# A change to a kernel

A Trainium2 kernel in raw Bass. Each change is traced through the code before it is run; then its result is given, and at the end why.

## The inputs

From the reference program:

~~~python
D_MODEL = 1024
BATCH = 1
SEQ = 512
DEPTH = 2
CONV_WIDTH = 3
HEAD_DIM = 64
N_HEADS = D_MODEL // HEAD_DIM
N_KV_GROUPS = 4
HEADS_PER_GROUP = N_HEADS // N_KV_GROUPS
N_BRANCH = 3
N_KV_SLOTS = 2 * N_BRANCH
CMP_BLOCK = 32
CMP_STRIDE = 16
CMP_HIDDEN = 256
SLC_BLOCK = 64
N_SELECT = 16
WINDOW = 512
Q_BLOCK = 128
FORCE_BONUS = 1000.0
ROPE_THETA = 10000.0
N_GROUPS = 4
EXPERTS_PER_GROUP = 8
N_EXPERTS = N_GROUPS * EXPERTS_PER_GROUP
TOP_K_INNER = 2
D_EXPERT = D_MODEL // 2
DISPATCH_ROWS = 256
RMS_EPS = 1e-6
kernel_name = 'hybrid_shortconv_nsa_hmoe'
_drawn_inputs = setup_inputs
def setup_inputs(seed: int = 0) -> dict:
    key = jax.random.key(seed)
    ks = iter(jax.random.split(key, 32))
    f32 = jnp.float32
    def nrm(shape, scale):
        return jax.random.normal(next(ks), shape, f32) * scale
    d = D_MODEL
    n_a = DEPTH // 2
    n_b = DEPTH - n_a
    gd = N_KV_GROUPS * HEAD_DIM
    qd = N_HEADS * HEAD_DIM
    cin = CMP_BLOCK * HEAD_DIM
    return {
        'x': nrm((BATCH, SEQ, d), 1.0),
        'positions': jnp.tile(jnp.arange(SEQ, dtype=jnp.int32)[None, :], (BATCH, 1)),
        'norm_mix': 1.0 + nrm((DEPTH, d), 0.02),
        'norm_ffn': 1.0 + nrm((DEPTH, d), 0.02),
        'conv_w_in': nrm((n_a, d, 3 * d), d ** -0.5),
        'conv_w': nrm((n_a, CONV_WIDTH, d), CONV_WIDTH ** -0.5),
        'conv_w_out': nrm((n_a, d, d), d ** -0.5),
        'norm_kv': 1.0 + nrm((d,), 0.02),
        'w_kv': nrm((d, N_KV_SLOTS * gd), d ** -0.5),
        'cmp_pos_k': nrm((CMP_BLOCK, HEAD_DIM), 0.1),
        'cmp_w1_k': nrm((cin, CMP_HIDDEN), cin ** -0.5),
        'cmp_w2_k': nrm((CMP_HIDDEN, HEAD_DIM), CMP_HIDDEN ** -0.5),
        'cmp_pos_v': nrm((CMP_BLOCK, HEAD_DIM), 0.1),
        'cmp_w1_v': nrm((cin, CMP_HIDDEN), cin ** -0.5),
        'cmp_w2_v': nrm((CMP_HIDDEN, HEAD_DIM), CMP_HIDDEN ** -0.5),
        'attn_w_in': nrm((n_b, d, qd + N_BRANCH * N_HEADS), d ** -0.5),
        'attn_w_out': nrm((n_b, qd, d), qd ** -0.5),
        'router_group_w': nrm((DEPTH, d, N_GROUPS), d ** -0.5),
        'router_group_b': nrm((DEPTH, N_GROUPS), 0.01),
        'router_expert_w': nrm((DEPTH, d, N_EXPERTS), d ** -0.5),
        'router_expert_b': nrm((DEPTH, N_EXPERTS), 0.01),
        'expert_w_gate': nrm((DEPTH, N_EXPERTS, d, D_EXPERT), d ** -0.5),
        'expert_w_up': nrm((DEPTH, N_EXPERTS, d, D_EXPERT), d ** -0.5),
        'expert_w_down': nrm((DEPTH, N_EXPERTS, D_EXPERT, d), D_EXPERT ** -0.5),
        'norm_final': 1.0 + nrm((d,), 0.02),
    }
def setup_inputs(seed=0):
    import zlib
    import numpy as np
    out = dict(_drawn_inputs(seed))
    spreads = {}
    factors = {'norm_kv': 6.137,
     'cmp_pos_k': 6.974,
     'router_group_b': 24.514,
     'norm_final': 8.478,
     'cmp_pos_v': 6.065}
    for name, (base, spread) in spreads.items():
        noise = np.random.default_rng([zlib.crc32(name.encode()), seed]).standard_normal(out[name].shape)
        drawn = base * np.exp(spread * noise) if base else spread * noise
        out[name] = __import__('jax').numpy.asarray(drawn.astype(out[name].dtype))
    for name, factor in factors.items():
        out[name] = (out[name] * factor).astype(out[name].dtype)
    return out
~~~

## The kernel

This version passes the check below. Parts that the changes do not touch are left out, as marked.

~~~python
from contextlib import ExitStack
import concourse.bass as bass
from concourse import mybir
ALU = mybir.AluOpType
ACT = mybir.ActivationFunctionType
AX = mybir.AxisListType
F32 = mybir.dt.float32
F32R = mybir.dt.float32r
BF16 = mybir.dt.bfloat16
I32 = mybir.dt.int32
U32 = mybir.dt.uint32
P = 128
S = 512
D = 1024
NT = S // P
NK = D // P
EPS = 1e-6
NEG = -1e30
HD = 64
NH = 16
NG = 4
HPG = NH // NG
NBR = 3
CMP = 32
STRIDE = 16
NCMP = (S - CMP) // STRIDE + 1
NBLK = 32
HID = 256
# ... lines 29 to 36 left out
E = G * EPG
F = D // 2
KF = F // P
C = 64
N_OVF = 2 * S // C
# ... lines 42 to 47 stand in the diff
    def step(self, ins):
        self.n += 1
        ins.then_inc(self.sem, 1)
        self.eng.wait_ge(self.sem, self.base + self.n)
class Mem:
    pass
def program(nc, a, out):
    with ExitStack() as ctx:
        m = Mem()
        m.a, m.out = a, out
        def sb(name, shape, dt=F32):
            return ctx.enter_context(nc.sbuf_tensor(name, shape, dt))
        def sem(name):
            return ctx.enter_context(nc.semaphore(name))
# ... lines 62 to 65 left out
        m.sem = stage_sem
        m.x = sb("x_res", [P, NT, D])
        m.raw = sb("raw", [P, NPIECE, PIECE])
        m.ident = sb("ident", [P, P])
# ... lines 70 to 76 stand in the diff
        m.wts = sb("wts", [P, NT, 2])
        m.novf = sb("novf", [1, 1], I32)
        m.ovf_e = sb("ovf_e", [1, N_OVF + 1], I32)
# ... lines 80 to 104 stand in the diff
    nc.all_engine_barrier()
def setup(nc, m):
    filled = m.sem("const_filled")
    m.x_in = [m.sem(f"x_in{t}") for t in range(NT)]
    with nc.Block() as block:
        @block.sync
        def _(sp):
            for t in range(NT):
                sp.dma_start(m.x[:, t, :], m.a["x"][0, t * P:(t + 1) * P, :]).then_inc(m.x_in[t], 16)
        @block.gpsimd
# ... lines 115 to 121 stand in the diff
                               pattern=[[-1, P]], channel_multiplier=1).then_inc(filled, 1)
            pool.affine_select(out=m.before[:], in_=m.ones[:], compare_op=ALU.is_gt, fill=0.0, base=0,
                               pattern=[[1, P]], channel_multiplier=-1).then_inc(filled, 1)
            pool.wait_ge(filled, 5)
            pool.tensor_copy(m.identb[:], m.ident[:]).then_inc(m.ready, 1)
# ... lines 127 to 133 left out
class Norm:
    def __init__(self, m, name, n):
        self.m, self.n = m, n
        self.ms, self.rt = m.sem(name + "_mean"), m.sem(name + "_root")
        self.own, self.xn = m.sem(name + "_own"), m.sem(name + "_normed")
        self.tr, self.ev = m.sem(name + "_transposed"), [m.sem(name + "_hT_act"), m.sem(name + "_hT_dve")]
# ... lines 140 to 144 left out
        m, own = self.m, Chain(dve, self.own)
# ... lines 146 to 164 left out
    def evacuate(self, eng, dve, outs):
        for k in range(dve, NK, 2):
            eng.wait_ge(self.tr, k + 1)
# ... lines 168 to 178 left out
def conv_mixer(nc, m):
    a = m.a
    CW = 256
    NCH = D // CW
    with ExitStack() as ctx:
        def sb(name, shape, dt=F32):
            return ctx.enter_context(nc.sbuf_tensor(name, shape, dt))
# ... lines 186 to 192 stand in the diff
        u = sb("c_u", [P, 2, S + 2])
        csb = sb("c_csb", [P, 2, S])
        y = sb("c_y", [P, 2, S])
        tmp = sb("c_tmp", [P, NT])
        zero = sb("c_zero", [P, D])
        s_zero, s_blank = m.sem("c_zero_set"), m.sem("c_blank_rows")
        nrm = Norm(m, "c", 0)
        s_gain, s_cw, s_wout = m.sem("c_gain_in"), m.sem("c_cw_in"), m.sem("c_wout_in")
        s_win = [m.sem(f"c_win{i}") for i in range(2)]
        s_proj, s_cc, s_own = m.sem("c_projected"), m.sem("c_copied"), m.sem("c_own2")
        s_sq, s_sq2 = m.sem("c_squares"), m.sem("c_squares_after")
        s_u, s_gated, s_o, s_res = m.sem("c_u_done"), m.sem("c_gated_done"), m.sem("c_out"), m.sem("c_res")
        block = ctx.enter_context(nc.Block())
        w_in = a["conv_w_in"][0].rearrange("(p k) (c n w) -> n c p k w", k=NK, c=3, w=CW)
        @block.sync
        def _(sp):
# ... lines 209 to 211 left out
            for n in range(NCH):
                if n >= 2:
                    sp.wait_ge(s_proj, 6 * (n - 1))
# ... lines 215 to 225 stand in the diff
            junk = y[:].rearrange("p b s -> p (b s)")
            sum_squares(act, m, s_sq, junk, lambda t: act.wait_ge(m.x_in[t], 16))
            nrm.scalar_root(act)
            act.wait_ge(s_gain, 16)
            nrm.evacuate(act, 0, [(hT, gain)])
            for j in range(NK):
                act.wait_ge(s_proj, 3 * j + 1)
                if j >= 2:
                    act.wait_ge(s_u, j - 1)
                act.activation(csb[:, j % 2, :], m.ps[3 * (j % 2)][:], ACT.Copy).then_inc(s_cc, 1)
            sum_squares(act, m, s_sq2, junk, lambda t: act.wait_ge(s_res, 2 * t + 2))
# ... lines 237 to 263 left out
        def _(pe):
            nrm.tensor(pe, xn)
            nrm.wait_hT(pe)
            for j in range(NK):
# ... lines 268 to 271 left out
                for i, c in enumerate((1, 2, 0)):
# ... lines 273 to 276 left out
                    mm.then_inc(s_proj, 1)
# ... lines 278 to 280 left out
def project_out(pe, m, feats, w, s_o):
    for t in range(NT):
        for h in range(2):
            for k in range(NK):
                mm = pe.matmul(m.ps[2 * t + h][:], feats[:, k, t * P:(t + 1) * P], w[:, k, h * 512:(h + 1) * 512],
                               start=(k == 0), stop=(k == NK - 1))
            mm.then_inc(s_o, 1)
def add_residual(dve, m, s_o, s_res):
    for i in range(2 * NT):
# ... lines 290 to 309 stand in the diff
            return ctx.enter_context(nc.sbuf_tensor(f"r{L}_{name}", shape, dt))
# ... lines 311 to 317 stand in the diff
        bias = sb("bias", [P, NL])
        lg = sb("lg", [P, NT, NL])
        t4 = [sb(f"t4_{i}", [P, NT, G]) for i in range(3)]
# ... lines 321 to 325 left out
        slot = sb("slot", [P, NT, E])
# ... lines 327 to 332 left out
        base = sb("base", [P, 2, E])
        tab = sb("tab", [1, N_OVF, E])
        tabf = sb("tabf", [1, N_OVF + 1])
        tmp = sb("tmp", [P, NT])
        nrm = Norm(m, f"r{L}", 1 + 2 * L)
# ... lines 338 to 344 stand in the diff
            sp.dma_start(gb[:], a["norm_ffn"][L:L + 1, :].broadcast_to([P, D])).then_inc(s_gb, 16)
            with nc.allow_non_contiguous_dma(reason="router weights are 1% of the bytes"):
                sp.dma_start(wr[:, :, 0:G], a["router_group_w"][L].rearrange("(p k) g -> p k g", k=NK)).then_inc(s_w, 16)
# ... lines 348 to 359 stand in the diff
            act.activation(c1[3][:], c1[2][:], ACT.Exp).then_inc(s_e, 1)
        @block.tensor
        def _(pe):
            nrm.tensor(pe, xn)
            nrm.wait_hT(pe)
            pe.wait_ge(s_w, 64)
            for t in range(NT):
                for k in range(NK):
                    mm = pe.matmul(m.ps[0][:, t * NL:(t + 1) * NL], hT[:, k, t * P:(t + 1) * P], wr[:, k, :],
                                   start=(k == 0), stop=(k == NK - 1))
            mm.then_inc(s_lg, 1)
            pe.wait_ge(s_one, 1)
            for t in range(NT):
                for t2 in range(t + 1):
                    mm = pe.matmul(m.ps[1][:, t * E:(t + 1) * E], (m.before if t2 == t else m.ones)[:],
                                   both[:, t2, :], start=(t2 == 0), stop=(t2 == t))
            for t in range(NT):
                mm = pe.matmul(m.ps[1][:, NT * E:(NT + 1) * E], m.ones[:], both[:, t, :],
                               start=(t == 0), stop=(t == NT - 1))
            mm.then_inc(s_rank, 1)
        @block.vector
        def _(dve):
# ... lines 382 to 384 left out
            for t in range(NT):
                dve.scalar_tensor_tensor(out=xn[:, t, :], in0=m.x[:, t, :], scalar=m.rstd[:, nrm.n, t:t + 1],
                                         in1=gb[:], op0=ALU.mult, op1=ALU.mult).then_inc(nrm.xn, 1)
            nrm.evacuate(dve, 1, [(hT, None)])
            own.step(dve.tensor_scalar(falling[:], m.iota[:, 0:E], -1.0, 64.0, ALU.mult, ALU.add))
            own.step(dve.tensor_scalar(t28[:], m.iota[:, 0:8].unsqueeze(1).broadcast_to([P, E, 8]),
# ... lines 391 to 397 stand in the diff
                return x.unsqueeze(2).broadcast_to([P, NT, n])
            own.step(dve.tensor_tensor(lg[:], m.ps[0][:, 0:NT * NL].rearrange("p (t n) -> p t n", t=NT),
                                       bias[:].unsqueeze(1).broadcast_to([P, NT, NL]), ALU.add))
            def first_max(vals, n, top, onehot, scratch):
                own.step(dve.tensor_reduce(top, vals, AX.X, ALU.max))
                own.step(dve.tensor_tensor(scratch, vals, bc(top, n), ALU.is_equal))
# ... lines 404 to 406 left out
            def down(n):
# ... lines 408 to 410 left out
            dve.tensor_tensor(t4[0][:], gl, bc(c1[0][:], G), ALU.subtract).then_inc(s_ge, 1)
# ... lines 412 to 438 left out
            dve.tensor_copy(m.idx[:], slotf[:]).then_inc(s_slots, 1)
# ... lines 440 to 446 left out
            own.step(dve.tensor_tensor(tab[:], inc[0:1, :].unsqueeze(1).broadcast_to([1, N_OVF, E]),
                                       m.iota[0:1, 0:N_OVF].unsqueeze(2).broadcast_to([1, N_OVF, E]), ALU.is_le))
            own.step(dve.memset(tabf[:, 0:1], float(E - 1)))
            own.step(dve.tensor_reduce(tabf[:, 1:], tab[:], AX.X, ALU.add))
# ... lines 451 to 792 stand in the diff
        junk = ctx.enter_context(nc.sbuf_tensor(f"k{L}_junk", [P, D], F32))
        s_in = [m.sem(f"k{L}_in{t}") for t in range(NT)]
        s_add, s_sq = m.sem(f"k{L}_added"), m.sem(f"k{L}_squares")
        block = ctx.enter_context(nc.Block())
        @block.scalar
        def _(act):
            sum_squares(act, m, s_sq, junk[:], lambda t: act.wait_ge(s_add, 2 * t + 2))
        @block.gpsimd
        def _(pool):
            for t in range(NT):
                for k in range(2):
                    pool.indirect_dma_start(out=rows[:, t, k, :], out_offset=None, in_=m.slots_y[:, :],
                                            in_offset=bass.IndirectOffsetOnAxis(ap=m.idx[:, t, k:k + 1], axis=0)
                                            ).then_inc(s_in[t], 16)
        @block.vector
        def _(dve):
            for t in range(NT):
                dve.wait_ge(s_in[t], 32)
                for k in range(2):
                    dve.scalar_tensor_tensor(out=m.x[:, t, :], in0=rows[:, t, k, :], scalar=m.wts[:, t, k:k + 1],
                                             in1=m.x[:, t, :], op0=ALU.mult, op1=ALU.add).then_inc(s_add, 1)
                    dve.wait_ge(s_add, 2 * t + k + 1)
def final_norm(nc, m):
    with ExitStack() as ctx:
        gb = ctx.enter_context(nc.sbuf_tensor("f_gb", [P, D], F32))
        y = ctx.enter_context(nc.sbuf_tensor("f_y", [P, NT, D], F32))
        tmp = ctx.enter_context(nc.sbuf_tensor("f_tmp", [P, NT], F32))
        nrm = Norm(m, "f", 4)
        s_gb, s_out = m.sem("f_gain_in"), m.sem("f_out")
        block = ctx.enter_context(nc.Block())
        out = m.out.rearrange("b (t p) d -> t p (b d)", p=P)
        @block.sync
        def _(sp):
            sp.dma_start(gb[:], m.a["norm_final"].rearrange("(a d) -> a d", a=1).broadcast_to([P, D])).then_inc(s_gb, 16)
            for t in range(NT):
                sp.wait_ge(nrm.xn, t + 1)
                sp.dma_start(out[t], y[:, t, :]).then_inc(s_out, 16)
            sp.wait_ge(s_out, 16 * NT)
        @block.scalar
        def _(act):
            nrm.scalar_root(act)
        @block.vector
        def _(dve):
            nrm.vector_stats(dve, tmp[:])
            dve.wait_ge(s_gb, 16)
            for t in range(NT):
                dve.scalar_tensor_tensor(out=y[:, t, :], in0=m.x[:, t, :], scalar=m.rstd[:, 4, t:t + 1], in1=gb[:],
                                         op0=ALU.mult, op1=ALU.mult).then_inc(nrm.xn, 1)
N_SHARED = 2
def shared_kv(nc, m, ctx):
# ... lines 843 to 853 left out
    with ExitStack() as both:
        def shared(name, shape):
            return both.enter_context(nc.sbuf_tensor("c2_" + name, shape, F32))
# ... lines 857 to 864 left out
        for stage, letter in ((norm_and_project, "b_"), (compress, "z_")):
            with ExitStack() as tmp:
                def sb(name, shape, dt=F32):
                    return tmp.enter_context(nc.sbuf_tensor(letter + name, shape, dt))
# ... lines 869 to 881 left out
    raw = sb("rawk", [P, 2, S])
    prod = sb("prod", [P, 2, S])
    xn = m.qr[:].rearrange("p k s -> p (k s)").rearrange("p (t d) -> p t d", t=NT)
# ... lines 885 to 889 left out
    nrm = Norm(m, "b", 2)
# ... lines 891 to 895 left out
    s_own, s_sin, s_ang, s_perm = m.sem("b_own2"), m.sem("b_sin"), m.sem("b_angles"), m.sem("b_perm")
# ... lines 897 to 933 left out
        def _(pool):
            for i in range(4):
                o = 32 * (i ^ 1)
                p = pool.tensor_copy(perm[:, 32 * i:32 * i + 32], m.ident[:, o:o + 32])
            p.then_inc(s_perm, 1)
# ... lines 939 to 1070 left out
def compress(nc, m, sb, z):
    NB = NG * NCMP
    w1, w2, blk = z.w1, z.w2, z.blk
    hid = sb("hid", [P, 2, HID])
    t1 = sb("t1", [P, 2, HID])
    hT = sb("hidT", [P, 2, 2, NB])
    s_hid, s_hs = m.sem("z_hidden"), m.sem("z_hid_sb")
    s_th, s_gelu, s_tr, s_hT, s_out = (m.sem(n) for n in ("z_tanh", "z_gelu", "z_tr", "z_hT", "z_out"))
    s_own, s_kc = m.sem("z_own"), m.sem("z_kc")
    with nc.Block() as block:
# ... lines 1081 to 1109 left out
        def _(act):
            for i in range(2):
                act.wait_ge(s_hs, i + 1)
                act.activation(t1[0:NB, i, :], t1[0:NB, i, :], ACT.Tanh, scale=(2 / PI) ** 0.5).then_inc(s_th, 1)
        @block.tensor
        def _(pe):
# ... lines 1116 to 1121 left out
            for i in range(2):
# ... lines 1123 to 1126 left out
                tr.then_inc(s_tr, 1)
            pe.wait_ge(s_hT, 2)
            for k in range(2):
                mm = pe.matmul(m.ps[4][0:64, 0:NB], w2[:, 0, k, :], hT[:, 0, k, :], start=(k == 0), stop=(k == 1))
            mm.then_inc(s_out, 1)
            for g in range(NG):
                for k in range(2):
                    mm = pe.matmul(m.ps[5][0:NCMP, g * HD:(g + 1) * HD], hT[:, 1, k, g * NCMP:(g + 1) * NCMP],
                                   w2[:, 1, k, :], start=(k == 0), stop=(k == 1))
            mm.then_inc(s_out, 1)
def attention(nc, m):
    a = m.a
    with ExitStack() as ctx:
        def sb(name, shape, dt=F32):
            return ctx.enter_context(nc.sbuf_tensor("t_" + name, shape, dt))
        causal = sb("causal", [P, P], BF16)
# ... lines 1143 to 1149 stand in the diff
        pc = sb("pc", [P, 2, NH, NBLK])
        pcT = sb("pcT", [P, 2, NG, P])
        cmx = sb("cmx", [P, 2, NH])
# ... lines 1153 to 1157 left out
        s_ctr, s_cT, s_cpv, s_co = (m.sem("t_cmp_" + n) for n in ("tr", "pT", "pv", "out"))
# ... lines 1159 to 1163 left out
        s_own, s_o, s_res, s_sq = m.sem("t_own"), m.sem("t_out"), m.sem("t_res"), m.sem("t_squares")
        steps = [(t, g, b) for t in range(NT) for g in range(NG) for b in range(N_SHARED)]
        before = [sum(t + 1 for t, g, b in steps[:i]) for i in range(len(steps) + 1)]
        def half_of(i, half):
            n = steps[i][0] + 1
            return range((n + 1) // 2) if half == 0 else range((n + 1) // 2, n)
        block = ctx.enter_context(nc.Block())
# ... lines 1171 to 1179 stand in the diff
            pool.wait_ge(s_z, 1)
            pool.affine_select(out=causal[:], in_=zero[:], compare_op=ALU.is_ge, fill=NEG, base=0,
                               pattern=[[-1, P]], channel_multiplier=1).then_inc(s_mask, 1)
            for t in range(NT):
                pool.affine_select(out=cmask[:, t, :], in_=zero[:, 0:NBLK], compare_op=ALU.is_ge, fill=NEG,
                                   base=t * P - (CMP - 1), pattern=[[-STRIDE, NBLK]],
                                   channel_multiplier=1).then_inc(s_mask, 1)
        @block.tensor
        def _(pe):
            def cmp_scores(t):
                if t >= 2:
                    pe.wait_ge(s_cmx, t - 1)
                for head in range(NH):
                    rows = slice(64 * (head % 2), 64 * (head % 2) + 64)
                    mm = pe.matmul(m.ps[2 * (t % 2) + head % 2][:, head // 2 * NBLK:(head // 2 + 1) * NBLK],
# ... lines 1195 to 1418 left out
    half = HD // 2
# ... lines 1420 to 1426 left out
~~~

## The check

Each version is built for the chip and then run in the instruction-level simulator with its race detector on. The run must end, and the outputs must be finite and agree with the reference within bounds. A version can fail by a data race, a semaphore race, a deadlock, NaN or inf, wrong values, a read of memory that it has not written, or a refusal by the build. The simulator fills memory that was never written with NaN and refuses most reads of bytes that still belong to an earlier tile.

## Change 1, to the kernel above

~~~diff
--- before.py
+++ after.py
@@ -42,6 +42,9 @@
 ROWS = (E + N_OVF) * C
 NPIECE = 6
 PIECE = 2048
+RING = 2 * NPIECE
+GRP = 4
+GS = GRP * C
 class Chain:
     def __init__(self, eng, sem, base=0):
         self.eng, self.sem, self.n, self.base = eng, sem, 0, base
@@ -70,7 +73,7 @@
         m.identb = sb("identb", [P, P], BF16)
         m.before = sb("before", [P, P], BF16)
         m.ones = sb("ones", [P, P], BF16)
-        m.iota = sb("iota", [P, P])
+        m.iota = sb("iota", [P, GS])
         m.ss = sb("ss", [P, 8])
         m.rstd = sb("rstd", [P, 5, NT])
         m.idx = sb("idx", [P, NT, 2], U32)
@@ -80,25 +83,29 @@
         m.ps = [ctx.enter_context(nc.psum_tensor(f"ps{i}", [P, 512], F32)) for i in range(8)]
         m.slots_y = nc.dram_tensor("slots_y", (ROWS, D), F32, kind="Internal").ap()
         m.ready = sem("constants_ready")
-        m.load = [[sem(f"load{L}_{q}") for q in range(NPIECE)] for L in range(2)]
+        m.load = [[sem(f"load{L}_{q}") for q in range(RING)] for L in range(2)]
         setup(nc, m)
-        conv_mixer(nc, m)
-        moe(nc, m, 0)
+        with ExitStack() as ringctx:
+            m.raw2 = ringctx.enter_context(nc.sbuf_tensor("raw2_0", [P, NPIECE, PIECE], F32))
+            conv_mixer(nc, m)
+            moe(nc, m, 0)
         combine(nc, m, 0)
         recycle_semaphores(nc, m)
         with ExitStack() as kvctx:
             shared_kv(nc, m, kvctx)
             attention(nc, m)
-        moe(nc, m, 1)
+        with ExitStack() as ringctx:
+            m.raw2 = ringctx.enter_context(nc.sbuf_tensor("raw2_1", [P, NPIECE, PIECE], F32))
+            moe(nc, m, 1)
         combine(nc, m, 1)
         final_norm(nc, m)
 def moe(nc, m, L):
     with ExitStack() as ctx:
-        w = Weights(nc, m, L, ctx)
-        m.xn = ctx.enter_context(nc.sbuf_tensor(f"m{L}_xn", [P, NT, D], F32))
+        m.xhi = ctx.enter_context(nc.sbuf_tensor(f"m{L}_xhi", [P, NT, D], F32R))
+        m.xlo = ctx.enter_context(nc.sbuf_tensor(f"m{L}_xlo", [P, NT, D], F32R))
         m.slot = ctx.enter_context(nc.sbuf_tensor(f"m{L}_slot", [P, NT, 2], F32))
-        router(nc, m, L, w)
-        experts(nc, m, L, w)
+        router(nc, m, L)
+        experts(nc, m, L)
 def recycle_semaphores(nc, m):
     nc.clear_and_free_semaphores(m.stage_sems)
     m.stage_sems = []
@@ -115,7 +122,7 @@
         def _(pool):
             pool.memset(m.ident[:], 0.0).then_inc(filled, 1)
             pool.memset(m.ones[:], 1.0).then_inc(filled, 1)
-            pool.iota(m.iota[:], [[1, P]], base=0, channel_multiplier=0,
+            pool.iota(m.iota[:], [[1, GS]], base=0, channel_multiplier=0,
                       allow_small_or_imprecise_dtypes=True).then_inc(filled, 1)
             pool.wait_ge(filled, 3)
             pool.affine_select(out=m.ident[:], in_=m.ident[:], compare_op=ALU.not_equal, fill=1.0, base=0,
@@ -186,7 +193,7 @@
         hT = sb("c_hT", [P, NK, S])
         gain = sb("c_gain", [P, NK])
         cw = sb("c_cw", [P, 3, NK])
-        win = sb("c_win", [P, 2, NK, 3, CW])
+        win = m.raw2[:].rearrange("p s x -> p (s x)").rearrange("p (b k c w) -> p b k c w", b=2, k=NK, c=3)
         wout = sb("c_wout", [P, NK, D])
         gated = sb("c_gated", [P, NK, S])
         xn = gated.rearrange("p k s -> p (k s)").rearrange("p (t d) -> p t d", t=NT)
@@ -215,11 +222,13 @@
                 for c in range(3):
                     sp.dma_start(win[:, n % 2, :, c, :], w_in[n, c]).then_inc(s_win[n % 2], 16)
             sp.dma_start(wout[:], a["conv_w_out"][0].rearrange("(j p) n -> p j n", p=P)).then_inc(s_wout, 16)
-            prefetch(sp, m, 0)
+            prefetch(sp, m, 0, range(NPIECE))
             sp.wait_ge(s_zero, 1)
             blank = [m.slots_y[i * P:(i + 1) * P, :] for i in range(E * C // P, ROWS // P)]
             for rows in blank:
                 sp.dma_start(rows, zero[:]).then_inc(s_blank, 16)
+            sp.wait_ge(s_proj, 3 * NK)
+            prefetch(sp, m, 0, range(NPIECE, RING))
             sp.wait_ge(s_blank, 16 * len(blank))
         @block.scalar
         def _(act):
@@ -290,20 +299,20 @@
         dve.wait_ge(s_o, i + 1)
         x = m.x[:, i // 2, (i % 2) * 512:(i % 2 + 1) * 512]
         dve.tensor_tensor(x, x, m.ps[i][:], ALU.add).then_inc(s_res, 1)
-def piece_src(m, L, q, e):
-    name = ("expert_w_gate", "expert_w_up", "expert_w_down")[q // 2]
-    w = m.a[name][L]
-    if q < 4:
-        w = w.rearrange("e (p h k) n -> h e p (k n)", p=P, h=2)[q % 2]
-    else:
-        w = w.rearrange("e (h p k) n -> h e p (k n)", h=2, p=P)[q % 2]
-    return w[e] if isinstance(e, int) else w[bass.ds(e, 1)].rearrange("e p n -> (e p) n")
-def prefetch(sp, m, L, slots=(0, 1, 4, 5, 2, 3)):
-    piece = {0: 0, 1: 1, 4: 2, 5: 3, 2: 4, 3: 5}
+PIECES = (("expert_w_gate", 0), ("expert_w_up", 0), ("expert_w_gate", 1), ("expert_w_up", 1),
+          ("expert_w_down", 0), ("expert_w_down", 1))
+def ring(m, slot):
+    return m.raw[:, slot, :] if slot < NPIECE else m.raw2[:, slot - NPIECE, :]
+def load_piece(sp, m, L, slot, e):
+    name, half = PIECES[slot % NPIECE]
+    rows = "e (h p k) n -> h e p (k n)" if name == "expert_w_down" else "e (p h k) n -> h e p (k n)"
+    w = m.a[name][L].rearrange(rows, p=P, h=2)[half]
+    w = w[e] if isinstance(e, int) else w[bass.ds(e, 1)].rearrange("e p n -> (e p) n")
+    sp.dma_start(ring(m, slot), w).then_inc(m.load[L][slot], 16)
+def prefetch(sp, m, L, slots):
     for slot in slots:
-        q = piece[slot]
-        sp.dma_start(m.raw[:, slot, :], piece_src(m, L, q, 0)).then_inc(m.load[L][slot], 16)
-def router(nc, m, L, w):
+        load_piece(sp, m, L, slot, slot // NPIECE)
+def router(nc, m, L):
     a = m.a
     with ExitStack() as ctx:
         def sb(name, shape, dt=F32):
@@ -311,7 +320,8 @@
         def sem(name):
             return m.sem(f"r{L}_{name}")
         NL = G + E
-        xn, slotf = m.xn, m.slot
+        slotf = m.slot
+        xn = sb("xn", [P, NT, D])
         hT = sb("hT", [P, NK, S])
         gb = sb("gb", [P, D])
         wr = sb("wr", [P, NK, NL])
@@ -338,7 +348,7 @@
         s_w, s_gb = sem("weights_in"), sem("gain_in")
         s_lg, s_one, s_rank = sem("logits"), sem("onehot"), sem("ranks")
         s_ge, s_e, s_own = sem("exp_ready"), sem("exp_done"), sem("own2")
-        s_slots = sem("slots_ready")
+        s_slots, s_xhi, s_xlo = sem("slots_ready"), sem("x_hi"), sem("x_lo")
         block = ctx.enter_context(nc.Block())
         @block.sync
         def _(sp):
@@ -348,12 +358,15 @@
                 sp.dma_start(wr[:, :, G:], a["router_expert_w"][L].rearrange("(p k) g -> p k g", k=NK)).then_inc(s_w, 16)
                 sp.dma_start(bias[:, 0:G], a["router_group_b"][L:L + 1, :].broadcast_to([P, G])).then_inc(s_w, 16)
                 sp.dma_start(bias[:, G:], a["router_expert_b"][L:L + 1, :].broadcast_to([P, E])).then_inc(s_w, 16)
-            w.load_second(sp)
+            if L == 1:
+                prefetch(sp, m, 1, range(NPIECE, RING))
         @block.scalar
         def _(act):
             nrm.scalar_root(act)
             nrm.evacuate(act, 0, [(hT, None)])
-            w.split_first(act, "act")
+            for t in range(NT):
+                act.wait_ge(nrm.xn, t + 1)
+                act.activation(m.xhi[:, t, :], xn[:, t, :], ACT.Copy).then_inc(s_xhi, 1)
             act.wait_ge(s_ge, 1)
             act.activation(t4[1][:], t4[0][:], ACT.Exp).then_inc(s_e, 1)
             act.wait_ge(s_ge, 2)
@@ -391,7 +404,10 @@
                                        1.0, float(C), ALU.add, ALU.mult))
             own.step(dve.memset(onef[:], 1.0))
             own.step(dve.tensor_scalar(base[:, 0, :], m.iota[:, 0:E], float(C), None, ALU.mult))
-            w.split_first(dve, "dve")
+            for t in range(NT):
+                dve.wait_ge(s_xhi, t + 1)
+                dve.tensor_tensor(m.xlo[:, t, :], xn[:, t, :], m.xhi[:, t, :].bitcast(F32),
+                                  ALU.subtract).then_inc(s_xlo, 1)
             dve.wait_ge(s_w, 64)
             dve.wait_ge(s_lg, 1)
             def bc(x, n):
@@ -451,342 +467,160 @@
             own.step(dve.tensor_scalar(tabf[:], tabf[:], float(E - 1), None, ALU.min))
             own.step(dve.tensor_copy(m.ovf_e[:], tabf[:]))
             own.step(dve.tensor_copy(m.novf[:], inc[0:1, E - 1:E]))
-        @block.gpsimd
-        def _(pool):
-            w.split_first(pool, "pool")
 def may_wait(eng, s, v):
     if not isinstance(v, int) or v > 0:
         eng.wait_ge(s, v)
-GATE, DOWN, UP = (0, 1), (2, 3), (4, 5)
-HI = ("act", "act", "dve", "act", "dve", "act")
-LO = ("dve", "pool", "dve", "pool", "dve", "dve")
-class Weights:
-    def __init__(self, nc, m, L, ctx):
-        self.m, self.L, self.parts = m, L, {}
-        self.s_hi = {"act": m.sem(f"w{L}_hi_act"), "dve": m.sem(f"w{L}_hi_dve")}
-        self.s_lo = {"dve": m.sem(f"w{L}_lo_dve"), "pool": m.sem(f"w{L}_lo_pool")}
-        self.s_used = m.sem(f"w{L}_used")
-        self.make_room(nc, ctx, "gate_up", GATE + UP)
-    def make_room(self, nc, ctx, name, pieces):
-        hi, lo = (ctx.enter_context(nc.sbuf_tensor(f"w{self.L}_{name}_{part}", [P, len(pieces), PIECE], F32R))
-                  for part in ("hi", "lo"))
-        for n, k in enumerate(pieces):
-            self.parts[k] = (hi[:, n, :], lo[:, n, :])
-    def made(self, eng, table, c, k, last=False):
-        who, first_step = table[k], isinstance(c, int) and c == 0
-        down = sum(table[q] == who for q in DOWN)
-        before = [q for q in range(k) if not (last and q in GATE) and not (first_step and q in DOWN)]
-        first = 0 if first_step else c * table.count(who) - down
-        may_wait(eng, (self.s_hi if table is HI else self.s_lo)[who],
-                 first + sum(table[q] == who for q in before) + 1)
-    def used(self, eng, c, k, last=False):
-        if isinstance(c, int) and c < 0 or isinstance(c, int) and c == 0 and k in DOWN:
-            return
-        if isinstance(c, int) and c == 0:
-            eng.wait_ge(self.s_used, {0: 1, 1: 2, 4: 3, 5: 4}[k])
-        else:
-            eng.wait_ge(self.s_used, c * NPIECE - 2 + k + 1 - (2 if last else 0))
-    def split(self, eng, who, c, k, last=False):
-        raw, (hi, lo) = self.m.raw[:, k, :], self.parts[k]
-        if HI[k] == who:
-            may_wait(eng, self.m.load[self.L][k], (c if k in DOWN else c + 1) * 16)
-            self.used(eng, c - 1, k)
-            h = eng.activation(hi, raw, ACT.Copy) if who == "act" else eng.tensor_copy(hi, raw)
-            h.then_inc(self.s_hi[who], 1)
-        if LO[k] == who:
-            self.made(eng, HI, c, k, last)
-            self.used(eng, c - 1, k)
-            eng.tensor_tensor(lo, raw, hi.bitcast(F32), ALU.subtract).then_inc(self.s_lo[who], 1)
-    def load(self, sp, c, k, q, e):
-        self.made(sp, LO, c - 1, k)
-        sp.dma_start(self.m.raw[:, k, :], piece_src(self.m, self.L, q, e)).then_inc(self.m.load[self.L][k], 16)
-    def split_first(self, eng, who):
-        for k in GATE + UP:
-            self.split(eng, who, 0, k)
-    def load_second(self, sp):
-        for k, q in zip(GATE + UP, range(4)):
-            self.load(sp, 1, k, q, 1)
-def experts(nc, m, L, w):
+def experts(nc, m, L):
     with ExitStack() as ctx:
         def sb(name, shape, dt=F32):
             return ctx.enter_context(nc.sbuf_tensor(f"e{L}_{name}", shape, dt))
         def sem(name):
             return m.sem(f"e{L}_{name}")
-        H = 2 * C
-        FH = F // 2
-        pick = sb("pick", [P, NT, H])
-        second = sb("second", [P, NT, H])
-        xst = sb("xst", [P, 2, NK, H], F32R)
-        w.make_room(nc, ctx, "down", DOWN)
-        part = sb("part", [P, 2, FH])
-        gate = sb("gate", [P, FH])
-        up = sb("up", [P, FH])
-        act_g = sb("act_g", [P, FH])
-        hid = sb("hid", [P, FH])
-        hst = sb("hst", [P, 2, 2, H], F32R)
-        ypart = sb("ypart", [C, D])
-        yrow = sb("yrow", [C, D])
-        s_st, s_eq, s_pick, s_moved = sem("y_out"), sem("slot_equal"), sem("picked"), sem("slot_moved")
-        s_xt, s_xhi, s_xlo = sem("x_transposed"), sem("x_hi"), sem("x_lo")
-        s_used = w.s_used
-        s_part = [sem("gate_part"), sem("up_part")]
-        s_sum = [sem("gate_sum"), sem("up_sum")]
-        s_sg, s_h = sem("silu"), sem("hidden")
-        s_ht, s_hhi, s_hlo = sem("h_transposed"), sem("h_hi"), sem("h_lo")
-        s_yp, s_y = sem("y_part"), sem("y_sum")
-        ps_x, ps_gu, ps_h, ps_y = m.ps[0:2], m.ps[2:4], m.ps[4], m.ps[5:7]
-        wait, made, used = may_wait, w.made, w.used
-        def pe_rows(pe, i, half):
-            wait(pe, s_pick, i + 1)
-            wait(pe, s_xlo, i * 2)
-            for k in range(4 * half, 4 * half + 4):
+        pick = sb("pick", [P, 2, NT, GS], F32R)
+        xT = sb("xT", [P, 2, NK, GS])
+        sg = sb("sg", [C, F])
+        hid = sb("hid", [C, F])
+        hT = sb("hT", [P, KF, C])
+        ysb = sb("ysb", [P, 2, D // 2])
+        s_pick, s_own = sem("picked"), sem("own")
+        s_xg, s_xev = sem("x_gathered"), sem("x_evicted")
+        s_used = sem("weights_used")
+        s_sg, s_hid = sem("silu"), sem("hidden")
+        s_ht, s_hev = sem("h_transposed"), sem("h_evicted")
+        s_yev, s_st = sem("y_evicted"), [sem("y_out_even"), sem("y_out_odd")]
+        ps_gu, ps_x, ps_h, ps_y = m.ps[0], m.ps[1:3], m.ps[3], m.ps[4:6]
+        load = m.load[L]
+        wait = may_wait
+        def pe_gather(pe, n):
+            g, kp = n // GRP, n % GRP
+            wait(pe, s_pick, g + 1)
+            wait(pe, s_xev, n - 1)
+            for i in range(2):
                 for t in range(NT):
-                    mm = pe.matmul(ps_x[k // 4][:, (k % 4) * P:(k % 4 + 1) * P], m.xn[:, t, k::NK], pick[:, t, :],
-                                   start=(t == 0), stop=(t == NT - 1))
-            if half:
-                mm.then_inc(s_xt, 1)
-        def pe_gate_up(pe, c, u, i, pieces):
-            wait(pe, s_xlo, c + 1)
-            for b, k in enumerate(pieces):
-                made(pe, LO, c, k)
-                if b == 0:
-                    wait(pe, s_sum[i], c)
+                    for x in (m.xhi, m.xlo):
+                        mm = pe.matmul(ps_x[n % 2][:, i * GS:(i + 1) * GS], x[:, t, 2 * kp + i::NK],
+                                       pick[:, g % 2, t, :],
+                                       start=(t == 0 and x is m.xhi), stop=(t == NT - 1 and x is m.xlo))
+            mm.then_inc(s_xg, 1)
+        def pe_gate_up(pe, c):
+            g, u = c // GRP, c % GRP
+            wait(pe, s_xev, GRP * (g + 1))
+            wait(pe, s_hid, c)
+            for b in range(2):
+                slots = [c % 2 * NPIECE + 2 * b + i for i in range(2)]
+                for slot in slots:
+                    wait(pe, load[slot], c // 2 * 16 + 16)
                 for kk in range(4):
-                    for part in range(2):
-                        mm = pe.matmul(ps_gu[i][:], xst[:, u, 4 * b + kk, :], w.parts[k][part][:, kk * F:(kk + 1) * F],
-                                       start=(b == 0 and kk == 0 and part == 0),
-                                       stop=(b == 1 and kk == 3 and part == 1))
+                    k = 4 * b + kk
+                    for i, slot in enumerate(slots):
+                        mm = pe.matmul(ps_gu[C - C * i:2 * C - C * i, :], xT[:, g % 2, k, u * C:(u + 1) * C],
+                                       ring(m, slot)[:, kk * F:(kk + 1) * F], start=(k == 0), stop=(k == NK - 1))
+                        if kk == 3:
+                            mm.then_inc(s_used, 1)
+        def pe_transpose(pe, c):
+            wait(pe, s_hid, c + 1)
+            wait(pe, s_hev, c)
+            for i in range(KF):
+                h, kk = i // 2, i % 2
+                tr = pe.transpose(ps_h[:, i * C:(i + 1) * C], hid[:, h * (F // 2) + kk:(h + 1) * (F // 2):2],
+                                  m.ident[0:C, 0:C])
+            tr.then_inc(s_ht, 1)
+        def pe_down(pe, c):
+            wait(pe, s_hev, c + 1)
+            wait(pe, s_yev, c - 1)
+            for h in range(2):
+                slot = c % 2 * NPIECE + 4 + h
+                wait(pe, load[slot], c // 2 * 16 + 16)
+                for kk in range(2):
+                    for n in range(2):
+                        mm = pe.matmul(ps_y[c % 2][n * C:(n + 1) * C, :], hT[:, 2 * h + kk, :],
+                                       ring(m, slot)[:, kk * D + n * 512:kk * D + (n + 1) * 512],
+                                       start=(h == 0 and kk == 0), stop=(h == 1 and kk == 1))
                 mm.then_inc(s_used, 1)
-        def pe_down(pe, c, last=False):
-            wait(pe, s_h, c)
-            wait(pe, s_hlo, c - 1)
-            for k in range(2):
-                mm = pe.transpose(ps_h[:, k * P:(k + 1) * P], hid[:, k::2], m.ident[:])
-            mm.then_inc(s_ht, 1)
-            wait(pe, s_hlo, c)
-            wait(pe, s_y, c - 1)
-            for h, k in enumerate(DOWN):
-                made(pe, LO, c, k, last)
-                for kk in range(2):
-                    for part in range(2):
-                        for n in range(2):
-                            mm = pe.matmul(ps_y[n][:], hst[:, kk, h, :],
-                                           w.parts[k][part][:, kk * D + n * 512:kk * D + (n + 1) * 512],
-                                           start=(h == 0 and kk == 0 and part == 0),
-                                           stop=(h == 1 and kk == 1 and part == 1))
-                mm.then_inc(s_used, 1)
-        def pe_step(pe, c, u):
-            start = isinstance(c, int) and c == 0
-            if start:
-                pe_rows(pe, 0, 0)
-                pe_rows(pe, 0, 1)
-            pe_gate_up(pe, c, u, 0, GATE)
-            if u == 1:
-                pe_rows(pe, (c + 1) // 2 if isinstance(c, int) else (c + 1) >> 1, 1)
-            if not start:
-                pe_down(pe, c)
-            if u == 0:
-                pe_rows(pe, 1 if start else (c >> 1) + 1, 0)
-            pe_gate_up(pe, c, u, 1, UP)
-        def act_hi(act, c, k, last=False):
-            if HI[k] == "act":
-                w.split(act, "act", c, k, last)
-        def act_part(act, c, i, at, k):
-            used(act, at, k)
-            wait(act, s_sum[i], c)
-            act.activation(part[0:C, i, :], ps_gu[i][C:H, 0:FH], ACT.Copy)
-            act.activation(part[C:H, i, :], ps_gu[i][0:C, FH:F], ACT.Copy).then_inc(s_part[i], 1)
-        def act_h_hi(act, c):
-            wait(act, s_ht, c)
-            used(act, c - 1, DOWN[1])
-            act.activation(hst[:, :, :, 0:C], ps_h[:, 0:2 * P].rearrange("p (k h c) -> p k h c", k=2, h=2),
-                           ACT.Copy).then_inc(s_hhi, 1)
-        def act_y(act, c, last=False):
-            used(act, c, DOWN[1], last)
-            wait(act, s_y, c - 1)
+        def pe_step(pe, c):
+            pe_gate_up(pe, c)
+            pe_gather(pe, c + GRP)
+            pe_transpose(pe, c)
+            pe_down(pe, c)
+        def act_rows(act, n):
+            g, kp = n // GRP, n % GRP
+            wait(act, s_xg, n + 1)
+            act.activation(xT[:, g % 2, 2 * kp:2 * kp + 2, :], ps_x[n % 2][:].rearrange("p (k s) -> p k s", k=2),
+                           ACT.Copy).then_inc(s_xev, 1)
+        def act_step(act, c):
+            wait(act, s_used, c * NPIECE + 4)
+            wait(act, s_hid, c)
+            act.activation(sg[:], ps_gu[C:2 * C, :], ACT.Silu).then_inc(s_sg, 1)
+            act_rows(act, c + GRP)
+            wait(act, s_used, c * NPIECE + 6)
+            wait(act, s_st[c % 2], c // 2 * 32)
+            act.activation(ysb[:, c % 2, :], ps_y[c % 2][:], ACT.Copy).then_inc(s_yev, 1)
+            act.wait_ge(s_yev, c + 1)
             for n in range(2):
-                act.activation(ypart[:, n * 512:(n + 1) * 512], ps_y[n][C:H, :], ACT.Copy).then_inc(s_yp, 1)
-            wait(act, s_y, c)
-            act.dma_start(m.slots_y[bass.ds(c * C - C, C), :], yrow[:]).then_inc(s_st, 16)
-        def rows_view(c, u):
-            return [(b, ps_x[b][:].rearrange("p (k u c) -> p k u c", k=4, u=2)[:, :, u, :],
-                     xst[:, u, 4 * b:4 * b + 4, :]) for b in range(2)]
-        def act_x_hi(act, c, u):
-            wait(act, s_xt, (c // 2 if isinstance(c, int) else c >> 1) + 1)
-            used(act, c - 2, UP[1])
-            wait(act, s_xlo, c)
-            for b, src, dst in rows_view(c, u):
-                act.activation(dst[:, :, 0:C], src, ACT.Copy).then_inc(s_xhi, 1)
-        def act_step(act, c, u):
-            start = isinstance(c, int) and c == 0
-            if start:
-                act_x_hi(act, 0, 0)
-                act_x_hi(act, 1, 1)
-            else:
-                act_hi(act, c, GATE[0])
-                act_hi(act, c, GATE[1])
-                act_part(act, c - 1, 1, c - 1, UP[1])
-                if u == 0:
-                    act_x_hi(act, c + 1, 1)
-                if not (isinstance(c, int) and c == 1):
-                    act_y(act, c - 1)
-                act_hi(act, c, DOWN[1])
-            act_part(act, c, 0, c, GATE[1])
-            if not start:
-                act_h_hi(act, c)
-            wait(act, s_sum[0], c + 1)
-            wait(act, s_h, c)
-            act.activation(act_g[:], gate[:], ACT.Silu).then_inc(s_sg, 1)
-            if not start:
-                act_hi(act, c, UP[1])
-            if u == 1:
-                act_x_hi(act, c + 1, 0)
-        def act_tail(act, c):
-            act_part(act, c - 1, 1, c - 1, UP[1])
-            for k in DOWN:
-                act_hi(act, c, k, True)
-            act_h_hi(act, c)
-            act_y(act, c - 1)
-            act_y(act, c, True)
-        split = w.split
-        def dve_sum(dve, c, i, dst):
-            wait(dve, s_part[i], c + 1)
-            wait(dve, (s_sg, s_h)[i], c)
-            dve.tensor_tensor(dst[0:C, :], ps_gu[i][0:C, 0:FH], part[0:C, i, :], ALU.add)
-            dve.tensor_tensor(dst[C:H, :], ps_gu[i][C:H, FH:F], part[C:H, i, :], ALU.add).then_inc(s_sum[i], 1)
-        def dve_hidden(dve, c):
-            dve_sum(dve, c - 1, 1, up)
-            wait(dve, s_sum[1], c)
-            wait(dve, s_sg, c)
-            wait(dve, s_ht, c - 1)
-            dve.tensor_tensor(hid[:], act_g[:], up[:], ALU.mult).then_inc(s_h, 1)
-        def dve_h_lo(dve, c):
-            wait(dve, s_hhi, c)
-            dve.tensor_tensor(hst[:, :, :, C:H], ps_h[:, 0:2 * P].rearrange("p (k h c) -> p k h c", k=2, h=2),
-                              hst[:, :, :, 0:C].bitcast(F32), ALU.subtract).then_inc(s_hlo, 1)
-        def dve_y(dve, c):
-            wait(dve, s_yp, 2 * c)
-            wait(dve, s_st, 16 * c - 16)
-            for n in range(2):
-                o = dve.tensor_tensor(yrow[:, n * 512:(n + 1) * 512], ps_y[n][0:C, :],
-                                      ypart[:, n * 512:(n + 1) * 512], ALU.add)
-            o.then_inc(s_y, 1)
-        def dve_pick(dve, i):
-            wait(dve, s_xt, i)
-            wait(dve, s_moved, i)
-            slots = m.iota[:].unsqueeze(1).broadcast_to([P, NT, H])
-            for k, dst in enumerate((pick, second)):
-                e = dve.tensor_tensor(dst[:], slots, m.slot[:, :, k:k + 1].broadcast_to([P, NT, H]), ALU.is_equal)
-            e.then_inc(s_eq, 1)
-        def dve_x_lo(dve, c, u):
-            wait(dve, s_xhi, c * 2 + 2)
-            for b, src, dst in rows_view(c, u):
-                o = dve.tensor_tensor(dst[:, :, C:H], src, dst[:, :, 0:C].bitcast(F32), ALU.subtract)
-            o.then_inc(s_xlo, 1)
-        def dve_step(dve, c, u):
-            start = isinstance(c, int) and c == 0
-            if start:
-                dve_pick(dve, 0)
-                dve_x_lo(dve, 0, 0)
-                dve_x_lo(dve, 1, 1)
-                dve_pick(dve, 1)
-            else:
-                if u == 0:
-                    dve_pick(dve, (c >> 1) + 1)
-                split(dve, "dve", c, GATE[0])
-                dve_hidden(dve, c)
-                if not (isinstance(c, int) and c == 1):
-                    dve_y(dve, c - 1)
-                if u == 0:
-                    dve_x_lo(dve, c + 1, 1)
-                split(dve, "dve", c, DOWN[0])
-            dve_sum(dve, c, 0, gate)
-            if not start:
-                dve_h_lo(dve, c)
-                split(dve, "dve", c, UP[0])
-                split(dve, "dve", c, UP[1])
-            if u == 1:
-                dve_x_lo(dve, c + 1, 0)
-        def dve_tail(dve, c):
-            dve_hidden(dve, c)
-            for k in DOWN:
-                split(dve, "dve", c, k, True)
-            dve_y(dve, c - 1)
-            dve_h_lo(dve, c)
-            dve_y(dve, c)
-        def pool_pick(pool, i):
-            wait(pool, s_eq, i + 1)
-            pool.tensor_tensor(pick[:], pick[:], second[:], ALU.add).then_inc(s_pick, 1)
-            pool.tensor_scalar(m.slot[:], m.slot[:], float(H), None, ALU.subtract).then_inc(s_moved, 1)
-        def pool_step(pool, c, u):
-            if isinstance(c, int) and c == 0:
-                pool_pick(pool, 0)
-                pool_pick(pool, 1)
-            elif u == 0:
-                pool_pick(pool, (c >> 1) + 1)
-            if not (isinstance(c, int) and c == 0):
-                for k in range(NPIECE):
-                    split(pool, "pool", c, k)
-        def pool_tail(pool, c):
-            for k in DOWN:
-                split(pool, "pool", c, k, True)
-            pool.wait_ge(s_st, c * 16)
-        sp_load = w.load
-        def sp_step(sp, c, e, before):
-            for k, q in ((0, 0), (1, 1)):
-                sp_load(sp, c, k, q, e)
-            for k, q in ((2, 4), (3, 5)):
-                sp_load(sp, c, k, q, before)
-            for k, q in ((4, 2), (5, 3)):
-                sp_load(sp, c, k, q, e)
-        def pipeline(eng, step, tail):
-            step(eng, 0, 0)
-            step(eng, 1, 1)
-            with eng.Fori(1, E // 2) as i:
-                step(eng, i * 2, 0)
-                step(eng, i * 2 + 1, 1)
+                act.dma_start(m.slots_y[c * C:(c + 1) * C, n * 512:(n + 1) * 512], ysb[n * C:(n + 1) * C, c % 2, :]
+                              ).then_inc(s_st[c % 2], 16)
+        def dve_pick(dve, own, g):
+            wait(dve, s_xg, GRP * (g - 1))
+            for t in range(NT):
+                e = dve.tensor_scalar(pick[:, g % 2, t, :], m.iota[:], m.slot[:, t, 0:1], None, ALU.is_equal)
+            own.step(e)
+            for t in range(NT):
+                e = dve.scalar_tensor_tensor(out=pick[:, g % 2, t, :], in0=m.iota[:], scalar=m.slot[:, t, 1:2],
+                                             in1=pick[:, g % 2, t, :].bitcast(F32), op0=ALU.is_equal, op1=ALU.add)
+            e.then_inc(s_pick, 1)
+            dve.wait_ge(s_pick, g + 1)
+            own.step(dve.tensor_scalar(m.slot[:], m.slot[:], float(GS), None, ALU.subtract))
+        def dve_step(dve, own, c):
+            wait(dve, s_sg, c + 1)
+            wait(dve, s_ht, c)
+            dve.tensor_tensor(hid[:], sg[:], ps_gu[0:C, :], ALU.mult).then_inc(s_hid, 1)
+            wait(dve, s_ht, c + 1)
+            wait(dve, s_used, c * NPIECE)
+            dve.tensor_copy(hT[:].rearrange("p k c -> p (k c)"), ps_h[:, 0:KF * C]).then_inc(s_hev, 1)
+            if c % GRP == 0:
+                dve_pick(dve, own, c // GRP + 2)
+        def chunks(eng, step):
+            for c in range(E):
+                step(c)
             n = eng.value_load(m.novf[0:1, 0:1], min_val=0, max_val=N_OVF)
             with eng.If(0 < n):
-                with eng.Fori(0, N_OVF // 4) as quad:
-                    with eng.If(quad * 4 < n):
-                        with eng.Fori(0, 2) as pair:
-                            j = quad * 4 + pair * 2
-                            with eng.If(j < n):
-                                step(eng, j + E, 0)
-                            with eng.If(j + 1 < n):
-                                step(eng, j + (E + 1), 1)
-            tail(eng, n + E)
+                for j in range(N_OVF):
+                    with eng.If(j < n):
+                        step(E + j)
+                eng.nop()
         block = ctx.enter_context(nc.Block())
         @block.sync
         def _(sp):
-            def expert(i):
-                return sp.value_load(m.ovf_e[0:1, bass.ds(i, 1)], min_val=0, max_val=E - 1)
-            sp_step(sp, 2, 2, 1)
-            with sp.Fori(3, E) as c:
-                sp_step(sp, c, c, c - 1)
-            n = sp.value_load(m.novf[0:1, 0:1], min_val=0, max_val=N_OVF)
-            with sp.If(0 < n):
-                with sp.Fori(0, N_OVF // 4) as quad:
-                    with sp.If(quad * 4 < n):
-                        with sp.Fori(0, 4) as i:
-                            j = quad * 4 + i
-                            with sp.If(j < n):
-                                sp_step(sp, j + E, expert(j + 1), expert(j))
-            e = expert(n)
-            for k, q in ((2, 4), (3, 5)):
-                sp_load(sp, n + E, k, q, e)
+            def step(c):
+                if c >= 2:
+                    e = c
+                    if c >= E:
+                        e = sp.value_load(m.ovf_e[0:1, c - E + 1:c - E + 2], min_val=0, max_val=E - 1)
+                    for j in range(NPIECE):
+                        sp.wait_ge(s_used, (c - 2) * NPIECE + j + 1)
+                        load_piece(sp, m, L, c % 2 * NPIECE + j, e)
+            chunks(sp, step)
         @block.scalar
         def _(act):
-            pipeline(act, act_step, act_tail)
+            for n in range(GRP):
+                act_rows(act, n)
+            chunks(act, lambda c: act_step(act, c))
+        @block.gpsimd
+        def _(pool):
+            n = pool.value_load(m.novf[0:1, 0:1], min_val=0, max_val=N_OVF)
+            pool.wait_ge(s_st[0], (n + (E + 1) >> 1) * 32)
+            pool.wait_ge(s_st[1], (n + E >> 1) * 32)
         @block.vector
         def _(dve):
-            pipeline(dve, dve_step, dve_tail)
-        @block.gpsimd
-        def _(pool):
-            pipeline(pool, pool_step, pool_tail)
+            own = Chain(dve, s_own)
+            dve_pick(dve, own, 0)
+            dve_pick(dve, own, 1)
+            chunks(dve, lambda c: dve_step(dve, own, c))
         @block.tensor
         def _(pe):
-            pipeline(pe, pe_step, lambda eng, c: pe_down(eng, c, True))
+            for n in range(GRP):
+                pe_gather(pe, n)
+            chunks(pe, lambda c: pe_step(pe, c))
 def combine(nc, m, L):
     with ExitStack() as ctx:
         rows = ctx.enter_context(nc.sbuf_tensor(f"k{L}_rows", [P, NT, 2, D], F32))
@@ -1143,7 +977,7 @@
         cmask = sb("cmask", [P, NT, NBLK])
         zero = sb("zero", [P, P])
         oT = m.q
-        wout = m.raw[:, 0:4, :].rearrange("p q (j n) -> p (q j) n", n=D)
+        wout = m.raw[:, 2:6, :].rearrange("p q (j n) -> p (q j) n", n=D)
         pr = sb("pr", [P, 3, HPG, S])
         prT_hi = sb("prT_hi", [P, 2, NT, HPG * P], F32R)
         prT_lo = sb("prT_lo", [P, 2, NT, HPG * P], F32R)
@@ -1171,9 +1005,9 @@
         @block.sync
         def _(sp):
             sp.dma_start(wout[:], a["attn_w_out"][0].rearrange("(j p) n -> p j n", p=P)).then_inc(s_wo, 16)
-            prefetch(sp, m, 1, (4, 5))
+            prefetch(sp, m, 1, (0, 1))
             sp.wait_ge(s_o, 2 * NT)
-            prefetch(sp, m, 1, (0, 1, 2, 3))
+            prefetch(sp, m, 1, (2, 3, 4, 5))
         @block.gpsimd
         def _(pool):
             pool.memset(zero[:], 0.0).then_inc(s_z, 1)
~~~

### Trace

1. The hunks, in order.
 - New constants `RING`=12, `GRP`=4, `GS`=256. `m.iota` grows to [P,256].
 - `m.load` has 12 semaphores per layer. `raw2_0` covers conv and moe 0, and `raw2_1` covers moe 1.
 - `moe` holds `xhi`/`xlo` in F32R. The class `Weights` goes.
 - Conv's `win` becomes a view of `raw2`. Slots 6-11 are prefetched after `s_proj`.
 - `PIECES`, `ring` and `load_piece` are new. The router owns `xn` and makes `xhi`/`xlo`.
 - `experts` is rewritten: banks 0; 1,2; 3; 4,5.
 - Attention's `wout` moves to `raw[:, 2:6]`, with prefetches (0,1) and then (2..5).

2. `win` view. b*k*c*w = 2*8*3*256 = 12288 = 6*2048, so the shape fits. Could the prefetch of slots 6-11 land on `win` still in use? SP waits `s_proj` at `3 * NK` = 24. Each of the 8 j trips gives 3 increments on matmuls, and PE matmuls complete in order. Value 24 is the last projection, after every read of `win`. All `win` loads precede that wait on SP, and the PE consumed them. No overlap.

3. Attention. `wout` uses raw slots 2-5 and the early prefetch uses 0,1, which is disjoint. Slots 2-5 are refilled after `s_o` reaches 8, the total from `project_out`. `load[1]` slots 6-11 are filled in router 1 into `raw2_1`, allocated after attention's block ended. Each `load[1]` semaphore gets 16 from exactly one prefetch. This agrees with `load[slot] >= c // 2 * 16 + 16` at c=0 and c=1.

4. Space. Experts: raw 48, raw2 48, x 16, xhi/xlo 32, pick 8, xT 16, sg 2, hid 2, hT 1, ysb 4, about 177 KiB plus small constants. Router: 48+48+16+32+xn 16+hT 16+gb 4 = 180 KiB. Its printed small buffers (wr 1.1, tab 2, base 0.25) and a few more of [NT,E] at 0.5 KiB each stay well below 208. Conv merely moves 48 KiB from `win` to `raw2`. Attention gains 512 bytes from iota; its total cannot be formed.

5. Router split. ACT waits `nrm.xn` t+1 and writes `xhi` t. DVE waits `s_xhi` t+1 and writes `xlo` t. Circular? ACT's stretch before it is `scalar_root` and `evacuate(act, 0)`, fed by DVE and PE work that precedes DVE's new loop. ACT's next wait, `s_ge`, comes from DVE after the loop. No cycle. `s_xlo` has no waiter, but experts is a later block. `xn` is written before either read.

6. Piece layout. Gate row is p*8+h*4+k. PE uses `k = 4 * b + kk` with slots 2b+i, where PIECES 0..3 are gate0, up0, gate1, up1. The gathered column m of `x[:, t, 2 * kp + i::NK]` is feature 8m+2kp+i, so xT[:, k] matches. Gate goes to partitions 64-127 (i=0) and up to 0-63. `Silu` reads `ps_gu[C:2 * C]`, which is gate. Down row is h*256+2p+kk, and hid's step-2 slice h*256+kk matches `hT[:, 2 * h + kk]`.

7. PSUM bits. Gate and up groups are open together in bank 0. Does one start clear the other? The Trainium skill (PSUM) states that `first_mm` clears the bank only on the 32-partition quadrants written. Quadrants 2,3 and 0,1 are disjoint. The same holds for the halves n=0,1 in `ps_y`. In `ps_x`, i=0 stops before i=1 starts in the same bank, so clearing bits leaves its data. The transposes accumulate nothing.

8. Gathers. Gather n needs `s_pick` n//4+1 and `s_xev` n-1. n=0,1 skip the latter. n=2 needs 1, that is bank 1 evicted by row 0. Last ordinary: c=31 gathers n=35, g=8, `s_pick` 9. DVE has made picks 0,1 and, at c=0,4..28, picks 2..9. Pick 9 waits `s_xg` 32, reached by gather 31 in PE step 27. No deadlock. Pick g overwrites group g-2 only after 4(g-1) gathers.

9. xT. Step c's `act_rows(c + 4)` writes the other parity from the group in use. At c=4 it writes group 2 over group 0; ACT has waited `s_used` 28, past chunk 4's gate/up, hence past chunk 3. PE chunk 4 needs `s_xev` 8, rows 0-7, which ACT finishes in step 3.

10. Per chunk. `s_hid` c guards reuse of sg and of bank 0: hid c-1 followed `s_sg` c, so both readers are done. hid is guarded by `s_ht` c, ps_h by `s_hev` c, and hT by `s_used` 6c (down c-1 ended). `ps_y[c % 2]` needs `s_yev` c-1, which covers chunk c-2. The step order PE gate, gather, transpose, down against ACT silu, rows, y and DVE hid, hT, pick has no backward wait.

11. Weight ring. `s_used` order is gate0, up0, gate1, up1, down0, down1, the same as j. Step 2 waits 1..6 and loads slots 0..5; load values become 32, and PE chunk 2 waits 32. c=31: slots 6-11 are reloaded at `s_used` 175..180, and PE waits 256. Two DMAs of one load semaphore are never in flight together. The indices ending loads are consumed, none left behind.

12. Output DMAs. Each chunk adds 32 to its parity's semaphore, and ACT waits c//2*32, every one issued so far. A partial count is never accepted, which answers the DMA page's warning on shared semaphores. ysb is read only after `s_yev` c+1. Python reads `n + (E + 1) >> 1` as (n+33)>>1; n=0 gives 16, n=1 gives 17 even chunks. The odd count (n+32)>>1 also agrees.

13. Overflow. j=0 is c=32: `ovf_e[1]`, the count entry after the initial `E - 1`, as the old `expert(j + 1)`. Trips run as a prefix, so the constant counts of `own` stay true. Pick 10 at c=32 waits `s_xg` 36, supplied by gather 35. SP now holds up to 16 unrolled `value_load`s; whether registers suffice is not settled by the printed lines.

14. Picks. Slots minus 256 per group are compared with iota 0..255, exact in fp32. `own.step(e)` waits before the in-place add, and `s_pick` g+1 is awaited before `m.slot` moves. Pick is 0 or 1 in F32R, so xhi and xlo rows sum to the original nearly exactly. Vector writes F32R in SBUF and reads one PSUM input at most.

15. Weighing. No fault was met. The riskiest access is the conv-time DMA into `raw2` over `win`, closed by `sp.wait_ge(s_proj, 3 * NK)`. The remaining doubt is a build limit on the unrolled conditional code. The forecast is a pass.

Verdict before the run: it passes the check (chance of passing: 77 in 100).

### Result

The version passed the check. It also gave the right result on a Trainium2 chip.

## Why change 1 passed

A near version failed with a data race:

~~~text
RaceCondition: Single-core race (core 0)
WRITE(m0_slot) without proper synchronization with prior op READ(m0_slot) which is DVE instruction #141, but this WRITE is only synchronized with DVE instructions through #140.
Prior Instruction I-2534 : DVE TensorScalarPtr wait:S[e0_own]>=1 out=[dt.float32r@e0_pick_set:[[2048, 128], [1, 256]]] in=[dt.float32@iota_set:[[256, 128], [1, 256]], dt.float32@m0_slot_set+1:[[8, 128], [1, 1]], dt.float32@e0_pick_set:[[2048, 128], [1, 256]]] op0=AluOpType.is_equal reverse0=False op1=AluOpType.add reverse1=False apply_transpose=False is_tensor_scalar_addr=False is_scalar_tensor_tensor=True is_tensor_tensor_scan=False negate_second_output=False 
[cut]
~~~

From that version to this one:

~~~diff
--- before.py
+++ after.py
@@ -569,4 +569,5 @@
                                              in1=pick[:, g % 2, t, :].bitcast(F32), op0=ALU.is_equal, op1=ALU.add)
             e.then_inc(s_pick, 1)
+            dve.wait_ge(s_pick, g + 1)
             own.step(dve.tensor_scalar(m.slot[:], m.slot[:], float(GS), None, ALU.subtract))
         def dve_step(dve, own, c):
@@ -588,5 +589,4 @@
                         step(E + j)
                 eng.nop()
-            return n
         block = ctx.enter_context(nc.Block())
         @block.sync
@@ -605,7 +605,10 @@
             for n in range(GRP):
                 act_rows(act, n)
-            n = chunks(act, lambda c: act_step(act, c))
-            act.wait_ge(s_st[0], (n + (E + 1) >> 1) * 32)
-            act.wait_ge(s_st[1], (n + E >> 1) * 32)
+            chunks(act, lambda c: act_step(act, c))
+        @block.gpsimd
+        def _(pool):
+            n = pool.value_load(m.novf[0:1, 0:1], min_val=0, max_val=N_OVF)
+            pool.wait_ge(s_st[0], (n + (E + 1) >> 1) * 32)
+            pool.wait_ge(s_st[1], (n + E >> 1) * 32)
         @block.vector
         def _(dve):
~~~

The tightest place is `dve_pick`. Four `scalar_tensor_tensor` instructions read `m.slot[:, t, 1:2]`, and then a `tensor_scalar` rewrites `m.slot` in place. In the passing version, `e.then_inc(s_pick, 1)` on the last reader is followed by `dve.wait_ge(s_pick, g + 1)`, so the write starts only after that reader has completed.

The near version lacked that wait. The other lines that differ only move the final waits on `s_st` from the Scalar queue to the Pool queue and drop `return n`; they do not touch `m.slot`. Its message names the pair's read: DVE #141, I-2534, with `m0_slot_set+1` as scalar and the start of `e0_pick_set` as output. That is the t=0 add of group 0. Its `wait:S[e0_own]>=1` is the first `own.step(e)`, after the four `is_equal` instructions, the last of which is #140. The next own step, the subtraction, was therefore ordered only through #140. The printed part of the message does not show the writing instruction, but the subtraction is the only instruction in `experts` that writes `m.slot`.

The deciding rule comes from the message: a DVE write to bytes that an earlier DVE instruction reads needs a wait that covers that reader's completion, or an explicit drain, before it, and queue order does not count. The Trainium skill (Vector engine) measures the related read-after-write case as unsafe; it does not measure this write-after-read.

The larger reuses also hold. Conv's `win` in `raw2` is closed by `sp.wait_ge(s_proj, 3 * NK)`, where 8 trips of 3 increments give 24. Weight slots are closed by `s_used`.

The trace in hindsight. The forecast was right. Step 14 decided it: it quotes the order that the near version broke, "`s_pick` g+1 is awaited before `m.slot` moves". Step 15 ranked the `raw2` access as riskiest; that access is closed too.

Recounted: `s_pick` 9 for gather 35, `s_xg` 32 for pick 9, `s_used` 175 to 180 and load value 256 at c=31, 177 KiB in experts and 180 KiB in the router.

The result settles the build doubt in step 13 about the unrolled `value_load` instructions, and the space in step 4, which rested partly on left-out buffers and on a total for attention that could not be formed. Whether the test inputs enter the overflow trips is not shown.

To carry over. When a rewrite updates an operand in place after a run of reads on the same Vector queue, check that a wait that covers the last reader, or an explicit drain, stands before the write; a wait on an earlier instruction of that engine does not cover it.
